# A change to a kernel

A Trainium2 kernel in Tile. Each change is traced through the code before it is run; then its result is given, and at the end why.

## The inputs

From the reference program:

~~~python
D_MODEL = 1024
BATCH = 1
SEQ = 256
DEPTH = 1
DEC_BATCH = 1
DEC_SEQ = 2048
PAST_LEN = 128
GRID_W = 64
WIN_ROWS = 8
WIN_COLS = 16
NA_HEADS = 8
NA_HEAD_DIM = D_MODEL // 16
NA_WIDTH = NA_HEADS * NA_HEAD_DIM
F_GROUPS = 8
F_GROUP_DIM = D_MODEL // 16
F_WIDTH = F_GROUPS * F_GROUP_DIM
MIX_WIDTH = NA_WIDTH + F_WIDTH
IN_WIDTH = 4 * NA_WIDTH + 2 * F_WIDTH
Q_BLOCK_COLS = 16
N_COL_BLOCKS = GRID_W // Q_BLOCK_COLS
K_SLAB_COLS = 2 * Q_BLOCK_COLS
RMS_EPS = 1e-6
NEG_INF = -1e30
kernel_name = 'hybrid_na_fourier_encoder'
_drawn_inputs = setup_inputs
def setup_inputs(seed: int = 0) -> dict:
    key = jax.random.key(seed)
    ks = jax.random.split(key, 12)
    f32 = jnp.float32
    nrm = lambda k, shp: jax.random.normal(k, shp, f32)
    return {
        'x_prompt': nrm(ks[0], (BATCH, SEQ, D_MODEL)),
        'x_sample': nrm(ks[1], (DEC_BATCH, DEC_SEQ, D_MODEL)),
        'w_in': nrm(ks[2], (DEPTH, D_MODEL, IN_WIDTH)) * D_MODEL ** -0.5,
        'rpb': nrm(ks[3], (DEPTH, NA_HEADS, 2 * WIN_ROWS - 1, 2 * WIN_COLS - 1)) * 0.5,
        'w_fourier': nrm(ks[4], (DEPTH, F_WIDTH, F_WIDTH)) * F_WIDTH ** -0.5,
        'b_fourier': nrm(ks[5], (DEPTH, F_WIDTH)) * 0.01,
        'g_pre': 1.0 + 0.1 * nrm(ks[6], (DEPTH, D_MODEL)),
        'g_na': 1.0 + 0.1 * nrm(ks[7], (DEPTH, NA_WIDTH)),
        'g_f': 1.0 + 0.1 * nrm(ks[8], (DEPTH, F_WIDTH)),
        'w_out': nrm(ks[9], (DEPTH, MIX_WIDTH, D_MODEL)) * MIX_WIDTH ** -0.5,
        'g_post': 1.0 + 0.1 * nrm(ks[10], (DEPTH, D_MODEL)),
    }
def setup_inputs(seed=0):
    import zlib
    import numpy as np
    out = dict(_drawn_inputs(seed))
    spreads = {}
    factors = {'b_fourier': 7.811}
    for name, (base, spread) in spreads.items():
        noise = np.random.default_rng([zlib.crc32(name.encode()), seed]).standard_normal(out[name].shape)
        drawn = base * np.exp(spread * noise) if base else spread * noise
        out[name] = __import__('jax').numpy.asarray(drawn.astype(out[name].dtype))
    for name, factor in factors.items():
        out[name] = (out[name] * factor).astype(out[name].dtype)
    return out
~~~

## The kernel

This version passes the check below.

~~~python
from collections import deque
from contextlib import ExitStack
import numpy as np
import concourse.bacc as bacc
import concourse.bass as bass
import concourse.tile as tile
from concourse import mybir
from concourse.bass_utils import run_bass_kernel_spmd
F32 = mybir.dt.float32
F32R = mybir.dt.float32r
I32 = mybir.dt.int32
AF = mybir.ActivationFunctionType
ALU = mybir.AluOpType
PSUM = bass.MemoryType.PSUM
DRAM = bass.MemoryType.DRAM
TP, TS = 256, 2048
T = TP + TS
D = 1024
KC = 8
NA = 512
EPS = 1e-6
BIG = 1e30
NCOL = 1154
NG = 9
ORDER = [0, 1, 8, 2, 3, 4, 5, 6, 7]
LAG = 3
FS = 9
FN = 5
YB = 3
FR = 4
FR0 = 3
AS = 12
MA = 20
WL = 13
XP = range(3, 14, 2)
AR = 13
WS0 = 1
PB = 3
WB = 3
EB = 4
MEND = 118
MAN = {mybir.EngineType.Activation, mybir.EngineType.DVE, mybir.EngineType.Pool, mybir.EngineType.SP}
def constants():
    c = {}
    c["ident"] = np.eye(128, dtype=np.float32)
    n1 = np.arange(128)
    f1 = np.zeros((128, 128))
    for k1 in range(64):
        f1[:, 2 * k1] = np.cos(2 * np.pi * ((k1 * n1) % 128) / 128)
        f1[:, 2 * k1 + 1] = np.sin(2 * np.pi * ((k1 * n1) % 128) / 128) if k1 else (-1.0) ** n1
    c["f1"] = f1
    nrm = 1.0 / np.sqrt(2048 * 64)
    n2 = np.arange(16)
    d = np.zeros((128, 16, 128))
    for g in range(16):
        for kl in range(4):
            k1 = 4 * g + kl
            for k2 in range(16):
                if k1:
                    k = k1 + 128 * k2
                elif k2 < 8:
                    k = 128 * k2
                else:
                    k = 64 + 128 * (k2 - 8)
                co = np.cos(2 * np.pi * ((n2 * k) % 2048) / 2048) * nrm
                si = np.sin(2 * np.pi * ((n2 * k) % 2048) / 2048) * nrm
                ca = k2 * 4 + kl
                cb = 64 + ca
                r0 = (kl * 2) * 16 + n2
                r1 = (kl * 2 + 1) * 16 + n2
                if k1:
                    d[r0, g, ca] = co
                    d[r1, g, ca] = -si
                    d[r0, g, cb] = si
                    d[r1, g, cb] = co
                else:
                    r = r0 if k2 < 8 else r1
                    d[r, g, ca] = co
                    d[r, g, cb] = si
    c["d2"] = d
    dn = np.zeros((128, 2))
    dn[:16, 0] = ((-1.0) ** n2) * nrm
    c["dnyq"] = dn
    n = np.arange(256)[:, None]
    k = np.arange(129)[None, :]
    ang = 2 * np.pi * ((n * k) % 256) / 256
    f256 = np.concatenate([np.cos(ang), np.sin(ang)], axis=1) / np.sqrt(256 * 64)
    c["f256"] = f256.reshape(2, 128, 258).transpose(1, 0, 2)
    j = np.arange(64)
    a64 = 2 * np.pi * ((j[:, None] * j[None, :]) % 64) / 64
    cs = np.zeros((128, 2, 128))
    for b in range(2):
        s = slice(64 * b, 64 * b + 64)
        cs[s, 0, s] = np.cos(a64)
        cs[s, 1, s] = np.sin(a64)
    c["cs"] = cs
    cm = np.zeros((128, 2, 40))
    for p in range(128):
        cc = 31 - p % 32
        for b in range(2):
            qc = 32 * b + cc
            ws = min(max(qc - 8, 0), 48)
            kc = 24 * b + np.arange(40)
            cm[p, b] = np.where((kc >= ws) & (kc < ws + 16), 0.0, BIG)
    c["cmask"] = cm.reshape(128, 80)
    rm = np.zeros((128, 11))
    for p in range(128):
        rr = p // 32
        i = np.arange(11)
        rm[p] = np.where((i - rr >= 0) & (i - rr < 8), 0.0, BIG)
    c["rmask"] = rm
    return {k: np.ascontiguousarray(v.astype(np.float32)) for k, v in c.items()}
def layout(inp):
    a = {}
    x = np.concatenate([inp["x_prompt"].reshape(TP, D), inp["x_sample"].reshape(TS, D)], 0)
    a["xn"] = x
    a["xt"] = x.reshape(18, 128, KC, 128).transpose(0, 3, 2, 1)
    w = inp["w_in"][0].reshape(KC, 128, 6, 512)
    q, k, v, za, u, zf = [w[:, :, i] for i in range(6)]
    a["wvu"] = np.stack([m[:, :, h * 256:(h + 1) * 256].reshape(2, 4, 128, 256).transpose(0, 2, 1, 3)
                         for m in (v, u) for h in range(2)])
    a["wz"] = np.stack([m[:, :, h * 128:(h + 1) * 128].transpose(1, 0, 2) for m in (zf, za, k, q) for h in range(4)])
    rpb = inp["rpb"][0]
    rp = np.zeros((4, 8, 12, 79), rpb.dtype)
    for rr in range(4):
        rp[rr, :, :, 24:55] = rpb[:, 3 - rr:15 - rr, :]
    a["rp"] = rp.reshape(4, 96, 79)
    a["wf"] = inp["w_fourier"][0].reshape(4, 128, 512).transpose(1, 0, 2)
    a["bf"] = inp["b_fourier"][0].reshape(4, 128).T
    a["gpre"] = inp["g_pre"][0].reshape(KC, 128).T
    a["gmix"] = np.concatenate([inp["g_na"][0], inp["g_f"][0]]).reshape(8, 128).T
    a["wo"] = inp["w_out"][0].reshape(2, 4, 128, D)
    a["gpost"] = inp["g_post"][0].reshape(1, D)
    return {k: np.ascontiguousarray(v) for k, v in a.items()}
def pbc(ap, n=128):
    return bass.AP(tensor=ap.tensor, offset=ap.offset, ap=[[0, n]] + [list(d) for d in ap.ap[1:]])
def newton(nc, y, s, t):
    if y.shape[-1] == 1:
        nc.vector.scalar_tensor_tensor(out=t, in0=y, scalar=s, in1=y, op0=ALU.mult, op1=ALU.mult)
    else:
        nc.vector.tensor_tensor(out=t, in0=y, in1=y, op=ALU.mult)
        nc.vector.tensor_tensor(out=t, in0=t, in1=s, op=ALU.mult)
    nc.vector.tensor_scalar(t, t, -0.5, 1.5, ALU.mult, ALU.add)
def rsqrt_act(nc, pool, dst, ssum, n, scale):
    s = pool.tile([128, n], F32, tag="rs", name="rs")
    nc.vector.tensor_scalar(s, ssum, scale, EPS, ALU.mult, ALU.add)
    y = pool.tile([128, n], F32, tag="ry", name="ry")
    nc.scalar.activation(y, s, AF.Sqrt)
    nc.vector.reciprocal(y, y)
    t = pool.tile([128, n], F32, tag="rt", name="rt")
    newton(nc, y, s, t)
    nc.vector.tensor_tensor(out=dst, in0=y, in1=t, op=ALU.mult)
def rsqrt_dve(nc, pool, dst, ssum, n, scale):
    s = pool.tile([128, n], F32, tag="ds", name="ds")
    nc.vector.tensor_scalar(s, ssum, scale, EPS, ALU.mult, ALU.add)
    i = pool.tile([128, n], I32, tag="di", name="di")
    nc.vector.tensor_scalar(i, s.bitcast(I32), 1, None, ALU.logical_shift_right)
    nc.vector.tensor_scalar(i, i, -1, 0x5F3759DF, ALU.mult, ALU.add)
    y = i.bitcast(F32)
    t = pool.tile([128, n], F32, tag="dt", name="dt")
    for k in range(3):
        newton(nc, y, s, t)
        o = dst if k == 2 else pool.tile([128, n], F32, tag="dy%d" % k, name="dy")
        nc.vector.tensor_tensor(out=o, in0=y, in1=t, op=ALU.mult)
        y = o
def mm3(nc, out, lh, ll, rh, rl, first, last):
    nc.tensor.matmul(out, lh, rh, start=first, stop=False)
    nc.tensor.matmul(out, lh, rl, start=False, stop=False)
    nc.tensor.matmul(out, ll, rh, start=False, stop=last)
def build(tc, A, O):
    nc = tc.nc
    es = ExitStack()
    es.enter_context(tc.manual_schedule(engines={mybir.EngineType.PE}))
    cst = es.enter_context(tc.tile_pool(name="cst", bufs=1))
    dr = es.enter_context(tc.tile_pool(name="dr", bufs=1, space=DRAM))
    qD = dr.tile([4, 2, 64, 2, T], F32, name="qD")
    kD = dr.tile([4, 2, 64, 2, T], F32, name="kD")
    vD = dr.tile([2, 36, 32, 512], F32, name="vD")
    zD = dr.tile([2, 512, T], F32, name="zD")
    ZD = dr.tile([128, 16, 512], F32, name="ZD")
    uD = dr.tile([TP, 512], F32, name="uD")
    invD = dr.tile([1, T], F32, name="invD")
    sD = dr.tile([1, T], F32, name="sD")
    oD = dr.tile([T, D], F32, name="oD")
    yD = dr.tile([2, 4, 128, T], F32, name="yD")
    woD = dr.tile([2, 2, 4, 128, D], F32, name="woD")
    ident = cst.tile([128, 128], F32, name="ident")
    ones = cst.tile([128, 1], F32, name="ones")
    nc.vector.memset(ones, 1.0)
    gpre = cst.tile([128, KC], F32, name="gpre")
    gpq = cst.tile([128, KC], F32, name="gpq")
    gmix = cst.tile([128, KC], F32, name="gmix")
    bfs = cst.tile([128, 4], F32, name="bfs")
    invt = cst.tile([128, 18], F32, name="invt")
    invu = cst.tile([128, 16], F32, name="invu")
    invf = cst.tile([128, 18], F32, name="invf")
    inva = cst.tile([128, 18], F32, name="inva")
    dnyq = cst.tile([128, 2], F32, name="dnyq")
    cm = cst.tile([128, 2, 40], F32, name="cm")
    rmask = cst.tile([128, 11], F32, name="rmask")
    pf = ExitStack()
    gp = pf.enter_context(tc.tile_pool(name="gp", bufs=NG))
    ph = ExitStack()
    hp = ph.enter_context(tc.tile_pool(name="hp", bufs=1))
    st = ph.enter_context(tc.tile_pool(name="st", bufs=2))
    ps = ph.enter_context(tc.tile_pool(name="psA", bufs=5, space=PSUM))
    hH = hp.tile([128, KC, T], F32R, name="hH")
    hL = hp.tile([128, KC, T], F32R, name="hL")
    inv_bc = hp.tile([128, T], F32, name="inv_bc")
    def gt(shape, dtype, name):
        return gp.tile(shape, dtype, tag="g", name=name)
    def load(shape, src, name):
        t = gt(shape, F32, name)
        nc.sync.dma_start(t, src)
        return t
    def split(raw, shape, g, eng):
        eng.tensor_tensor(out=raw, in0=raw, in1=g.unsqueeze(2).to_broadcast(shape), op=ALU.mult)
        wh = gt(shape, F32R, "wh")
        nc.scalar.copy(wh, raw)
        wl = gt(shape, F32R, "wl")
        nc.vector.tensor_tensor(out=wl, in0=raw, in1=wh.bitcast(F32), op=ALU.subtract)
        return wh, wl
    WS = [128, 4, 256]
    def load_vu(i):
        return [load(WS, A["wvu"][i, j], "wr") for j in range(2)]
    def split_vu(raws, eng):
        return [split(raws[j], WS, gpre[:, 4 * j:4 * j + 4], eng) for j in range(2)]
    def xload(c):
        return load([128, KC, 128], A["xt"][c], "xr")
    man = ExitStack()
    man.enter_context(tc.manual_schedule(engines=MAN))
    warm = cst.tile([128, 1], F32, name="warm")
    nc.scalar.activation(warm, ones, AF.Sqrt)
    raws = [gt(WS, F32, "wr")]
    nc.sync.dma_start(raws[0][:, :2], A["wvu"][0, 0][:, :2])
    nc.sync.dma_start(gpre, A["gpre"])
    xs = [gt([128, KC, 128], F32, "xr")]
    nc.sync.dma_start(xs[0][:, :4], A["xt"][0][:, :4])
    nc.sync.dma_start(raws[0][:, 2:], A["wvu"][0, 0][:, 2:])
    nc.sync.dma_start(xs[0][:, 4:], A["xt"][0][:, 4:])
    raws.append(load(WS, A["wvu"][0, 1], "wr"))
    xs.append(xload(1))
    w = []
    for j in range(2):
        wh = gt(WS, F32R, "wh")
        wl = gt(WS, F32R, "wl")
        w.append((wh, wl))
    ws = [w]
    def split0(j, ks):
        wh, wl = w[j]
        for k in ks:
            g = gpre[:, 4 * j + k:4 * j + k + 1]
            nc.scalar.activation(wh[:, k], raws[j][:, k], AF.Copy, scale=g)
            nc.vector.scalar_tensor_tensor(out=wl[:, k], in0=raws[j][:, k], scalar=g, in1=wh[:, k].bitcast(F32),
                                           op0=ALU.mult, op1=ALU.subtract)
    def x_split(c):
        cs = slice(c * 128, c * 128 + 128)
        for ks in (slice(0, 4), slice(4, 8)) if c == 0 else (slice(0, 8),):
            nc.scalar.copy(hH[:, ks, cs], xs[c][:, ks])
            (nc.gpsimd if c in XP else nc.vector).tensor_tensor(out=hL[:, ks, cs], in0=xs[c][:, ks],
                                                                in1=hH[:, ks, cs].bitcast(F32), op=ALU.subtract)
            if c == 0:
                split0(ks.start // 4, (2, 3) if ks.start == 0 else range(4))
    def x_square(c):
        xr = xs[c]
        nc.scalar.activation(xr, xr, AF.Square)
        sq = st.tile([128, 128], F32, tag="sq", name="sq", bufs=4)
        nc.vector.tensor_reduce(out=sq, in_=xr.rearrange("p k t -> p t k"), axis=mybir.AxisListType.X, op=ALU.add)
        return sq
    def proj_tok(out, cols, w):
        for k in range(KC):
            wh, wl = w[k // 4]
            mm3(nc, out, hH[:, k, cols], hL[:, k, cols], wh[:, k % 4, :], wl[:, k % 4, :], k == 0, k == KC - 1)
    def v_mm(c):
        t = c % 18
        p = ps.tile([128, 256], F32, tag="pz" if c % 7 > 4 else "mm", name="pv", bufs=2 if c % 7 > 4 else 5)
        proj_tok(p, slice(t * 128, t * 128 + 128), ws[c // 18])
        return p
    def v_out(c, p):
        half, t = divmod(c, 18)
        o = st.tile([128, 512], F32, tag="f", name="vo", bufs=3)
        nc.scalar.activation(o[:, :256], p, AF.Copy, scale=invt[:, t:t + 1])
        for r in range(2):
            nc.sync.dma_start(vD[:, 2 * t + r, :, half * 256:half * 256 + 256], o[64 * r:64 * r + 64, :256])
    f1 = st.tile([128, 128], F32, name="f1", bufs=1)
    f1h = st.tile([128, 128], F32R, name="f1h", bufs=1)
    f1l = st.tile([128, 128], F32R, name="f1l", bufs=1)
    split0(0, (0, 1))
    sqs_, vps = {}, {}
    x_split(0)
    x_split(1)
    xs.append(xload(2))
    xs.append(xload(3))
    sqs_[0] = x_square(0)
    pst = None
    for c in range(36):
        if c + 2 < 18:
            x_split(c + 2)
            if c + 4 < 18:
                xs.append(xload(c + 4))
        vps[c] = v_mm(c)
        if 3 <= c <= 19 and c % 2 == 1:
            rsqrt_act(nc, st, invt[:, c - 3:c - 1], pst, 2, 1.0 / D)
        if c + 1 < 18:
            sqs_[c + 1] = x_square(c + 1)
        if c % 2 == 0 and 2 <= c <= 18:
            pst = ps.tile([128, 2], F32, tag="st", name="pst", bufs=1)
            for j in range(2):
                nc.tensor.matmul(pst[:, j:j + 1], sqs_.pop(c - 2 + j), ones, start=True, stop=True)
        if 3 <= c:
            v_out(c - 3, vps.pop(c - 3))
        if c == 19:
            nc.sync.dma_start(invD.rearrange("o (t p) -> p (o t)", p=128), invt)
            nc.sync.dma_start(invu, invD[0:1, TP:].rearrange("o (p n) -> p (o n)", n=16))
            nc.sync.dma_start(inv_bc, pbc(invD[0:1, :]))
        if c == 7:
            for t, n in ((ident, "ident"), (gmix, "gmix"), (bfs, "bf"), (dnyq, "dnyq"), (rmask, "rmask"), (f1, "f1")):
                nc.sync.dma_start(t, A[n])
            nc.sync.dma_start(cm, A["cmask"].rearrange("p (b x) -> p b x", b=2))
        if c == 10:
            nc.vector.tensor_scalar(gpq, gpre, -0.125, None, ALU.mult)
            nc.scalar.copy(f1h, f1)
            nc.vector.tensor_tensor(out=f1l, in0=f1, in1=f1h.bitcast(F32), op=ALU.subtract)
        if c == WL:
            raws = load_vu(1)
            ws.append([])
        if c in (WL + 2, WL + 3):
            j = c - WL - 2
            ws[1].append(split(raws[j], WS, gpre[:, 4 * j:4 * j + 4], nc.gpsimd))
        if c == MA:
            man.close()
        if c == 21:
            raws = load_vu(2)
    for c in (33, 34, 35):
        v_out(c, vps.pop(c))
    pend = []
    def u_stage1(n2, half, uh, ul):
        pz = ps.tile([128, 256], F32, tag="pz", name="pz", bufs=2)
        mm3(nc, pz, f1h, f1l, uh[:, :256], ul[:, :256], True, True)
        z = st.tile([128, 512], F32, tag="f", name="z", bufs=3)
        nc.vector.tensor_copy(z[:, :256], pz)
        nc.sync.dma_start(ZD[:, n2, half * 256:half * 256 + 256], z[:, :256])
    BS = [128, KC, 128]
    for half in range(2):
        w = split_vu(raws, nc.gpsimd)
        if half == 0:
            raws = load_vu(3)
        hs = slice(half * 256, half * 256 + 256)
        for t in range(2):
            p = ps.tile([128, 256], F32, tag="mm", name="pu")
            proj_tok(p, slice(t * 128, t * 128 + 128), w)
            o = st.tile([128, 512], F32, tag="f", name="uo", bufs=3)
            nc.scalar.activation(o[:, :256], p, AF.Copy, scale=invt[:, t:t + 1])
            nc.sync.dma_start(uD[t * 128:t * 128 + 128, hs], o[:, :256])
        for n2 in range(16):
            p = ps.tile([128, 256], F32, tag="mm", name="pu")
            proj_tok(p, slice(TP + n2, T, 16), w)
            uf = st.tile([128, 512], F32, tag="f", name="uf", bufs=3)
            nc.scalar.activation(uf[:, :256], p, AF.Copy, scale=invu[:, n2:n2 + 1])
            uh = st.tile([128, 512], F32R, tag="fh", name="uh", bufs=2)
            nc.scalar.copy(uh[:, :256], uf[:, :256])
            ul = st.tile([128, 256], F32R, tag="ul", name="ul", bufs=1)
            nc.vector.tensor_tensor(out=ul, in0=uf[:, :256], in1=uh[:, :256].bitcast(F32), op=ALU.subtract)
            if pend:
                u_stage1(*pend.pop())
            pend.append((n2, half, uh, ul))
        if half == 1:
            nraw = load(BS, A["wz"][0], "wr")
            nw = split(nraw, BS, gpre, nc.gpsimd)
    u_stage1(*pend.pop())
    CH = [slice(0, 256)] + [slice(TP + 512 * i, TP + 512 * i + 512) for i in range(4)]
    for b in range(16):
        kind, blk = divmod(b, 4)
        wh, wl = nw
        if b < 15:
            nw = split(load(BS, A["wz"][b + 1], "wr"), BS, gpq if b + 1 >= 12 else gpre, nc.gpsimd)
        hf, c = divmod(b // 2, 4)
        if b % 2 == 0:
            wraw = load([128, D], A["wo"][hf, c], "wr")
        else:
            g = gmix[:, hf * 4 + c:hf * 4 + c + 1]
            oh = gt([128, D], F32R, "wh")
            nc.scalar.activation(oh, wraw, AF.Copy, scale=g)
            ol = gt([128, D], F32R, "wl")
            nc.vector.scalar_tensor_tensor(out=ol, in0=wraw, scalar=g, in1=oh.bitcast(F32), op0=ALU.mult,
                                           op1=ALU.subtract)
            nc.sync.dma_start(woD[hf, 0, c], oh.bitcast(F32))
            nc.sync.dma_start(woD[hf, 1, c], ol.bitcast(F32))
        rows = slice(blk * 128, blk * 128 + 128)
        for cs in CH:
            n = cs.stop - cs.start
            p = ps.tile([128, 512], F32, tag="mm", name="pz")
            for k in range(KC):
                mm3(nc, p[:, :n], wh[:, k, :], wl[:, k, :], hH[:, k, cs], hL[:, k, cs], k == 0, k == KC - 1)
            f = st.tile([128, 512], F32, tag="f", name="f", bufs=3)
            if kind < 3:
                nc.vector.tensor_tensor(out=f[:, :n], in0=p[:, :n], in1=inv_bc[:, cs], op=ALU.mult)
            else:
                nat = lambda a, i: a.rearrange("p (a r b c) -> p a r b c", r=4, b=2, c=32)[:, :, :, i, :]
                for i in range(2):
                    nc.vector.tensor_tensor(
                        out=f[:, :n].rearrange("p (a b r c) -> p a b r c", b=2, r=4, c=32)[:, :, i, :, ::-1],
                        in0=nat(p[:, :n], i), in1=nat(inv_bc[:, cs], i), op=ALU.mult)
            if kind < 2:
                nc.scalar.activation(f[:, :n], f[:, :n], AF.Silu)
                nc.sync.dma_start(zD[kind, rows, cs], f[:, :n])
            else:
                dst = kD if kind == 2 else qD
                fh = st.tile([128, 512], F32R, tag="fh", name="fh", bufs=2)
                nc.scalar.copy(fh[:, :n], f[:, :n])
                nc.gpsimd.tensor_tensor(out=f[:, :n].bitcast(F32R), in0=f[:, :n], in1=fh[:, :n].bitcast(F32),
                                        op=ALU.subtract)
                for i, src in enumerate((fh[:, :n].bitcast(F32), f[:, :n])):
                    nc.sync.dma_start(dst[blk, i, :, :, cs].rearrange("d h t -> h d t"), src)
    def load_z(gq):
        r = []
        for j in range(2):
            z = gt([128, 2, 512], F32, "zg")
            for i in range(2):
                g8 = (gq * 4 + 2 * j + i) * 8
                nc.sync.dma_start(z[:, i, :], ZD[g8:g8 + 8].rearrange("o n c -> (o n) c"))
            r += [z[:, 0, :], z[:, 1, :]]
        return r
    def load_d(j):
        return load([128, 8, 128], A["d2"][:, 8 * j:8 * j + 8, :], "d2")
    zgs = [load_z(0)]
    d2 = [load_d(0)]
    zgs.append(load_z(1))
    d2.append(load_d(1))
    ph.close()
    kp0 = es.enter_context(tc.tile_pool(name="kp0", bufs=1, side="right"))
    tp = es.enter_context(tc.tile_pool(name="tp", bufs=1, side="right"))
    jl = es.enter_context(tc.tile_pool(name="jl", bufs=3, side="right"))
    pq_ = ExitStack()
    sqp = pq_.enter_context(tc.tile_pool(name="sqp", bufs=1, side="right"))
    sqs = sqp.tile([128, T], F32, name="sqs")
    ab = pf.enter_context(tc.tile_pool(name="ab", bufs=1))
    pss = es.enter_context(tc.tile_pool(name="psS", bufs=2, space=PSUM))
    ptb = [pss.tile([128, 512], F32, name=f"ptb{i}", bufs=1) for i in range(2)]
    for x in ptb:
        nc.vector.memset(x, 0.0)
    ps = pf.enter_context(tc.tile_pool(name="psF", bufs=3, space=PSUM))
    pg = ExitStack()
    sm = pg.enter_context(tc.tile_pool(name="smF", bufs=1))
    f256 = sm.tile([128, 2, 258], F32, name="f256")
    nc.sync.dma_start(f256, A["f256"])
    up = sm.tile([128, 2, 512], F32, name="up")
    nc.sync.dma_start(up, uD.rearrange("(t p) c -> p t c", p=128))
    cs2 = sm.tile([128, 2, 128], F32, name="cs2")
    nc.sync.dma_start(cs2, A["cs"])
    wf = sm.tile([128, 4, 512], F32, name="wf")
    nc.sync.dma_start(wf, A["wf"])
    AB = []
    for c in range(4):
        th = ab.tile([128, 2, NCOL], F32R, name=f"abh{c}")
        tl = ab.tile([128, 2, NCOL], F32R, name=f"abl{c}")
        AB.append((th, tl))
    def split_ps(dh, dl, src):
        nc.scalar.copy(dh, src)
        nc.vector.tensor_tensor(out=dl, in0=src, in1=dh.bitcast(F32), op=ALU.subtract)
    def stage2(gq, zg, c):
        th, tl = AB[c]
        p = ps.tile([128, 4, 128], F32, tag="b", name="pab")
        for g in range(4):
            nc.tensor.matmul(p[:, g, :], zg[g][:, c * 128:c * 128 + 128], d2[gq // 2][:, (gq % 2) * 4 + g, :],
                             start=True, stop=True)
        for m in range(2):
            src = p[:, :, m * 64:m * 64 + 64].rearrange("p g (k l) -> p g k l", l=4)
            v = lambda a: a[:, m, :1024].rearrange("p (k q g l) -> p q g k l", k=16, q=4, g=4)[:, gq]
            split_ps(v(th), v(tl), src)
        if gq == 0:
            p = ps.tile([128, 2], F32, tag="a", name="pny")
            nc.tensor.matmul(p, zg[0][:, c * 128:c * 128 + 128], dnyq, start=True, stop=True)
            split_ps(th[:, :, 1024:1025], tl[:, :, 1024:1025], p.unsqueeze(2))
        if gq == 2:
            p = ps.tile([128, 2, 129], F32, tag="a", name="pup")
            for t in range(2):
                nc.tensor.matmul(p.rearrange("p m n -> p (m n)"), up[:, t, c * 128:c * 128 + 128], f256[:, t, :],
                                 start=t == 0, stop=t == 1)
            split_ps(th[:, :, 1025:1154], tl[:, :, 1025:1154], p)
    PQ = []
    def pq(m):
        th, tl = [], []
        for c in range(4):
            if c % 2 == 0:
                h = gt([128, 2, 512], F32R, "pqh")
                l = gt([128, 2, 512], F32R, "pql")
            p = ps.tile([128, 512], F32, tag="a", name="ppq")
            nc.tensor.matmul(p, cs2[:, m, :], wf[:, c, :], start=True, stop=True)
            split_ps(h[:, c % 2, :], l[:, c % 2, :], p)
            th.append(h[:, c % 2, :])
            tl.append(l[:, c % 2, :])
        PQ.append((th, tl))
    for gq in range(4):
        for c in range(4):
            stage2(gq, zgs[gq], c)
        if gq < 2:
            zgs.append(load_z(gq + 2))
        if gq == 2:
            pq(0)
    pq(1)
    pg.close()
    def load_k(pool, pr, nq=4):
        kk, jobs = [], []
        n = 2 * T // nq
        for i in range(2):
            t = pool.tile([128, 2, T], F32R, tag="k%d" % i, name="kt")
            kk.append(t.rearrange("p h (r c) -> p h r c", c=64))
            for q in range(nq):
                src = kD[pr, i].rearrange("d h t -> d (h t)")[:, q * n:q * n + n]
                src = bass.AP(tensor=src.tensor, offset=src.offset, ap=[[0, 2]] + [list(x) for x in src.ap])
                dst = t.rearrange("p h t -> p (h t)")[:, q * n:q * n + n].bitcast(F32)
                jobs.append((dst, src))
        return kk, jobs
    def load_t(pr):
        tt = tp.tile([128, 2, 2, 480], F32, tag="tt", name="tt")
        jobs = []
        R = A["rp"]
        for b in range(2):
            for rr in range(4):
                src = bass.AP(tensor=R.tensor, offset=R.offset + (rr * 96 + pr * 24) * 79 + (8 if b == 0 else 0),
                              ap=[[1, 32], [79, 24], [1, 40]])
                jobs.append((tt[32 * rr:32 * rr + 32, b].rearrange("p h (i x) -> p (h i) x", x=40), src))
        return tt, jobs
    def mask_t(tt, b, h):
        v = tt[:, b, h].rearrange("p (i x) -> p i x", x=40)
        nc.gpsimd.tensor_tensor(out=v, in0=cm[:, b].unsqueeze(1).to_broadcast([128, 12, 40]), in1=v,
                                op=ALU.subtract)
    def mask_i(ti, tt, b, h):
        nc.gpsimd.tensor_tensor(out=ti[:, b, h].rearrange("p (i x) -> p i x", x=40),
                                in0=tt[:, b, h, :440].rearrange("p (i x) -> p i x", x=40),
                                in1=rmask.unsqueeze(2).to_broadcast([128, 11, 40]), op=ALU.add)
    vmain = {}
    def get_v(pr, key):
        if (pr, key) not in vmain:
            t = jl.tile([128, 2, 128], F32, tag="vm", name="vm", bufs=6)
            blk = key % 9
            nc.sync.dma_start(t, vD[:, 4 * blk:4 * blk + 4, :, pr * 128:pr * 128 + 128]
                              .rearrange("b r c e -> (r c) b e"))
            vmain[pr, key] = t
        return vmain[pr, key]
    def units_of(pr):
        units = []
        for rb in ORDER:
            if rb == 0:
                g = dict(k0=0, nr=4, t0=4, blks=[0])
            elif rb == 1:
                g = dict(k0=4, nr=8, t0=4, blks=[1, 2])
            elif rb == 8:
                g = dict(k0=28, nr=8, t0=0, blks=[7 + 9, 8 + 9])
            else:
                g = dict(k0=4 * rb - 4, nr=11, t0=0, blks=[rb - 1, rb, rb + 1])
            g["rb"] = rb
            g["pr"] = pr
            for b in range(2):
                for h in range(2):
                    units.append((g, b, h))
        return units
    def prep(g):
        rb, pr = g["rb"], g["pr"]
        cs = slice(pr * 128, pr * 128 + 128)
        ts = slice(rb * 256, rb * 256 + 256)
        q = jl.tile([128, 2, 256], F32R, tag="q", name="q", bufs=3)
        nc.sync.dma_start(q.bitcast(F32), qD[pr, :, :, :, ts].rearrange("i d h t -> (i d) h t"))
        g["q"] = q
        g["v"] = [get_v(pr, x) for x in g["blks"]]
        ve = jl.tile([88, 2, 128], F32, tag="ve", name="ve", bufs=3)
        for b in range(2):
            c0 = 0 if b == 0 else 24
            nc.sync.dma_start(ve[:8 * g["nr"], b, :], vD[1 - b, g["k0"]:g["k0"] + g["nr"], c0:c0 + 8, cs])
        g["ve"] = ve
        za = jl.tile([128, 256], F32, tag="za", name="za", bufs=3)
        nc.sync.dma_start(za, zD[1, cs, ts])
        g["za"] = za
    U = [units_of(pr) for pr in range(4)]
    knext, jobs = load_k(kp0, 0, 2)
    for d, x in jobs:
        nc.sync.dma_start(d, x)
    ttn, jobs = load_t(0)
    tin = tp.tile([128, 2, 2, 440], F32, tag="ti", name="ti")
    for d, x in jobs:
        nc.sync.dma_start(d, x)
    for b in range(2):
        for h in range(2):
            mask_t(ttn, b, h)
            mask_i(tin, ttn, b, h)
    prep(U[0][0][0])
    prep(U[0][4][0])
    pg = ExitStack()
    sm = pg.enter_context(tc.tile_pool(name="smY", bufs=2))
    sqy = pq_.enter_context(tc.tile_pool(name="sqy", bufs=1, side="right"))
    m0 = sm.tile([128, 1], F32, name="m0", bufs=1)
    for e in range(4):
        Y = sqy.tile([128, T], F32, tag="Y", name="Y", bufs=1)
        for ti in range(3):
            n = 386 if ti == 2 else 384
            cs = slice(384 * ti, 384 * ti + n)
            p1 = ps.tile([128, 512], F32, tag="a", name="py1")
            p2 = ps.tile([128, 512], F32, tag="b", name="py2")
            es_ = slice(e * 128, e * 128 + 128)
            for m, p in ((0, p1), (1, p2)):
                for c in range(4):
                    mm3(nc, p[:, :n], PQ[m][0][c][:, es_], PQ[m][1][c][:, es_],
                        AB[c][0][:, m, cs], AB[c][1][:, m, cs], c == 0, c == 3)
            t1 = sm.tile([128, 386], F32, tag="t1", name="t1", bufs=3)
            nc.scalar.activation(t1[:, :n], p1[:, :n], AF.Identity, bias=bfs[:, e:e + 1])
            if e == 0 and ti == 0:
                nc.scalar.activation(m0, t1[:, 0:1], AF.Exp, scale=0.0)
            def comb(out, sl, op, view=None):
                a, b = t1[:, sl], p2[:, sl]
                if view is not None:
                    a, b = view(a), view(b)
                nc.vector.tensor_tensor(out=out, in0=a, in1=b, op=op)
            nk = 4 if ti == 2 else 6
            k20 = 6 * ti
            v3 = lambda a: a.rearrange("p (k l) -> p k l", l=64)
            l0 = 1 if ti else 0
            Y3 = Y[:, TP:].rearrange("p (k l) -> p k l", l=128)
            comb(Y3[:, k20:k20 + nk, l0:64], slice(0, nk * 64), ALU.subtract, lambda a: v3(a)[:, :, l0:64])
            kend = 15 - k20 - nk
            comb(Y3[:, 15 - k20:kend if kend >= 0 else None:-1, 127:64:-1], slice(0, nk * 64), ALU.add,
                 lambda a: v3(a)[:, :, 1:64])
            Yt = Y[:, TP:].rearrange("p (k l) -> p k l", l=64)
            col = lambda a: a.rearrange("p (k l) -> p k l", l=64)[:, :, 0:1]
            if ti == 0:
                comb(Yt[:, 30:20:-2, 0:1], slice(64, 384), ALU.add, col)
            elif ti == 1:
                comb(Yt[:, 12:16:2, 0:1], slice(0, 128), ALU.subtract, col)
                comb(Yt[:, 20:16:-2, 0:1], slice(0, 128), ALU.add, col)
                comb(Yt[:, 1:9:2, 0:1], slice(128, 384), ALU.subtract, col)
                comb(Yt[:, 31:23:-2, 0:1], slice(128, 384), ALU.add, col)
            else:
                comb(Yt[:, 9:17:2, 0:1], slice(0, 256), ALU.subtract, col)
                comb(Yt[:, 23:15:-2, 0:1], slice(0, 256), ALU.add, col)
                comb(Y[:, TP + 1024:TP + 1025], slice(256, 257), ALU.subtract)
                comb(Y[:, 0:129], slice(257, 386), ALU.subtract)
                comb(Y[:, 255:128:-1], slice(258, 385), ALU.add)
        nc.sync.dma_start(yD[1, e], Y)
        for i in range(3):
            ts = slice(i * 768, i * 768 + 768)
            if e == 0:
                nc.scalar.activation(sqs[:, ts], Y[:, ts], AF.Square)
            elif e < 3:
                sq = sm.tile([128, 768], F32, tag="sqf", name="sqf", bufs=2)
                nc.scalar.activation(sq, Y[:, ts], AF.Square)
                nc.gpsimd.tensor_tensor(out=sqs[:, ts], in0=sqs[:, ts], in1=sq, op=ALU.add)
    pg.close()
    pf.close()
    ET = mybir.EngineType
    order = ExitStack()
    order.enter_context(tc.manual_schedule(engines=MAN))
    pt = ExitStack()
    jp = pt.enter_context(tc.tile_pool(name="jp", bufs=2))
    sm = pt.enter_context(tc.tile_pool(name="smA", bufs=2))
    ps = pt.enter_context(tc.tile_pool(name="psT", bufs=1, space=PSUM))
    ysq = sm.tile([128, T], F32, name="ysq", bufs=1)
    wo1 = sm.tile([128, 2, 4, D], F32R, name="wo1", bufs=1)
    gpb = sm.tile([128, D], F32, name="gpb", bufs=1)
    def f_norm(j):
        if j == 0:
            fn.append(ps.tile([128, 128], F32, tag="pv", name="pna", bufs=2))
        for t in range(6 * j, 6 * j + 6):
            nc.tensor.matmul(fn[0][:, t:t + 1], sqs[:, t * 128:t * 128 + 128], ones, start=True, stop=True)
        if j == 2:
            rsq_ops(invf, fn[0][:, :18], 18, 1.0 / 512, None)
    tiles = [{"t": t, "half": 1} for t in range(18)]
    tiles += [{"t": 2 * rb + j, "half": 0} for rb in ORDER for j in range(2)]
    for a, b in zip(tiles, tiles[1:]):
        a["next"], b["prev"] = b, a
    def ys_load(d):
        t, half = d["t"], d["half"]
        ts = slice(t * 128, t * 128 + 128)
        n = 4 if half else 3
        d["raw"] = sm.tile([128, 4, 128], F32, tag="yr", name="yr")
        nc.sync.dma_start(d["raw"][:, :n], yD[half, :n, :, ts].rearrange("c p t -> p c t"))
        if half:
            d["z"] = sm.tile([128, 4, 128], F32, tag="yz", name="yz", bufs=1)
            nc.sync.dma_start(d["z"], zD[0, :, ts].rearrange("(c p) t -> p c t", p=128))
    def ys_mul(d):
        if d["half"]:
            nc.gpsimd.tensor_tensor(out=d["raw"], in0=d["raw"], in1=d["z"], op=ALU.mult)
    def ys_split(d):
        n = 4 if d["half"] else 3
        h = sm.tile([128, 4, 128], F32R, tag="yh", name="yh")
        l = sm.tile([128, 4, 128], F32R, tag="yl", name="yl")
        d["h"], d["l"] = h, l
        nc.scalar.copy(h[:, :n], d["raw"][:, :n])
        nc.vector.tensor_tensor(out=l[:, :n], in0=d["raw"][:, :n], in1=h[:, :n].bitcast(F32), op=ALU.subtract)
        if "last" in d:
            ys_last(d)
    def ys_last(d):
        h, l, src = d["h"], d["l"], d["last"]
        nc.scalar.copy(h[:, 3], src)
        nc.vector.tensor_tensor(out=l[:, 3], in0=src, in1=h[:, 3].bitcast(F32), op=ALU.subtract)
    def ox_load(d):
        t = d["t"]
        tr = slice(t * 128, t * 128 + 128)
        d["of"] = sm.tile([128, D], F32, tag="of", name="of2")
        nc.sync.dma_start(d["of"], oD[tr, :])
        d["xt"] = sm.tile([128, D], F32, tag="xt", name="xt")
        nc.sync.dma_start(d["xt"], A["xn"][tr, :])
    def f_evac(d, n, p):
        t = d["t"]
        if n == 0:
            d["o"] = sm.tile([128, D], F32, tag="xt", name="ofs")
        o = d["o"]
        ns = slice(n * 512, n * 512 + 512)
        if n:
            nc.scalar.activation(o[:, ns], p, AF.Copy, scale=invf[:, t:t + 1])
            nc.sync.dma_start(oD[t * 128:t * 128 + 128, :], o)
        else:
            nc.vector.tensor_scalar(o[:, ns], p, invf[:, t:t + 1], None, ALU.mult)
    def a_norm(rb):
        p = ps.tile([128, 128], F32, tag="pv", name="pna", bufs=2)
        for j in range(2):
            t = 2 * rb + j
            nc.tensor.matmul(p[:, j:j + 1], ysq[:, t * 128:t * 128 + 128], ones, start=True, stop=True)
        rsq_ops(inva[:, 2 * rb:2 * rb + 2], p[:, :2], 2, 1.0 / 512, None)
        dq.append(lambda: normed.add(rb))
    def a_evac(d, n, p):
        t = d["t"]
        tr = slice(t * 128, t * 128 + 128)
        if n == 0:
            d["sa"] = sm.tile([128, 4], F32, tag="sa", name="sa")
        of, xt, sa = d["of"], d["xt"], d["sa"]
        ns = slice(n * 512, n * 512 + 512)
        nc.vector.scalar_tensor_tensor(out=of[:, ns], in0=p, scalar=inva[:, t:t + 1], in1=of[:, ns],
                                       op0=ALU.mult, op1=ALU.add)
        jk = sm.tile([128, 512], F32, tag="jk", name="jk", bufs=1)
        nc.scalar.activation(jk, of[:, ns], AF.Square, accum_out=sa[:, n:n + 1])
        nc.gpsimd.tensor_tensor(out=of[:, ns], in0=of[:, ns], in1=gpb[:, ns], op=ALU.mult)
        if n == 0:
            d["open"] = True
            dq.append(lambda: nc.vector.tensor_scalar(sa[:, 2:3], sa[:, 0:1], 1.0 / D, EPS, ALU.mult, ALU.add))
        else:
            rsq_ops(sa[:, 3:4], sa[:, 1:2], 1, 1.0 / D, sa[:, 2:3])
            for x in range(2):
                dq.append(lambda x=x: a_out(d, x))
    def a_out(d, x):
        t = d["t"]
        tr = slice(t * 128, t * 128 + 128)
        of, xt, sa = d["of"], d["xt"], d["sa"]
        ns = slice(512 * x, 512 * x + 512)
        if True:
            nc.vector.scalar_tensor_tensor(out=xt[:, ns], in0=of[:, ns], scalar=sa[:, 3:4], in1=xt[:, ns],
                                           op0=ALU.mult, op1=ALU.add)
            nc.sync.dma_start(O["yo"][tr, ns], xt[:, ns])
        if x:
            del d["open"]
    fq = deque((d, n) for d in tiles for n in range(2))
    cur = []
    dq = deque()
    normed = set()
    fn = []
    an = deque()
    def dstep(k=2):
        while k and dq:
            dq.popleft()()
            k -= 1
    def rsq_ops(dst, ssum, n, scale, add):
        V = nc.vector
        c = {}
        def first():
            c["s"] = sm.tile([128, n], F32, tag="ds%d" % n, name="ds")
            c["i"] = sm.tile([128, n], I32, tag="di%d" % n, name="di")
            c["t"] = sm.tile([128, n], F32, tag="dt%d" % n, name="dt")
            c["y"] = c["i"].bitcast(F32)
            if n == 1:
                V.scalar_tensor_tensor(out=c["s"], in0=ssum, scalar=scale, in1=add, op0=ALU.mult, op1=ALU.add)
            else:
                V.tensor_scalar(c["s"], ssum, scale, EPS, ALU.mult, ALU.add)
        def half_step(k):
            y, s, t = c["y"], c["s"], c["t"]
            if k == 0:
                if n == 1:
                    V.scalar_tensor_tensor(out=t, in0=y, scalar=s, in1=y, op0=ALU.mult, op1=ALU.mult)
                else:
                    V.tensor_tensor(out=t, in0=y, in1=y, op=ALU.mult)
            elif k == 1:
                V.tensor_tensor(out=t, in0=t, in1=s, op=ALU.mult)
            elif k == 2:
                V.tensor_scalar(t, t, -0.5, 1.5, ALU.mult, ALU.add)
            else:
                o = dst if k == 4 else sm.tile([128, n], F32, tag="dy%d" % n, name="dy")
                V.tensor_tensor(out=o, in0=y, in1=t, op=ALU.mult)
                c["y"] = o
        if n == 1:
            dq.append(first)
        else:
            first()
        dq.append(lambda: V.tensor_scalar(c["i"], c["s"].bitcast(I32), 1, None, ALU.logical_shift_right))
        dq.append(lambda: V.tensor_scalar(c["i"], c["i"], -1, 0x5F3759DF, ALU.mult, ALU.add))
        for r in range(3):
            for k in (0, 2, 3 + (r == 2)) if n == 1 else (0, 1, 2, 3 + (r == 2)):
                dq.append(lambda k=k: half_step(k))
    def fill(k):
        while k > 0:
            if not cur:
                if not fq:
                    return
                d, n = fq[0]
                if n == 0 and not d["half"] and "last" not in d:
                    return
                fq.popleft()
                e = d.get("next")
                if n == 0 and e:
                    ys_mul(e)
                    if "next" in e:
                        ys_load(e["next"])
                elif e:
                    ys_split(e)
                    dstep()
                    if not e["half"]:
                        while "open" in d["prev"]:
                            dstep()
                        ox_load(e)
                cur.append([d, n, 0, ps.tile([128, 512], F32, tag="po", name="po", bufs=2)])
            d, n, j, p = cur[0]
            half, t = d["half"], d["t"]
            ns = slice(n * 512, n * 512 + 512)
            c, x = divmod(j, 3)
            wh, wl = WO[half]
            lh = d["l"] if x == 2 else d["h"]
            rh = wl if x == 1 else wh
            nc.tensor.matmul(p, lh[:, c], rh[:, c, ns], start=j == 0, stop=j == 11)
            k -= 1
            cur[0][2] += 1
            if j == 11:
                cur.pop()
                while not half and t // 2 not in normed:
                    if not dq:
                        a_norm(an.popleft()[0])
                    dstep()
                (f_evac if half else a_evac)(d, n, p)
    cnt = [0]
    def scores(u):
        g, b, h = u["g"], u["b"], u["h"]
        nr = g["nr"]
        n = nr * 40
        kh, kl = KK[u["pr"]]
        s = ps.tile([128, 440], F32, tag="s", name="s", bufs=2)
        ql = g["q"][:, h, 128 * b:128 * b + 128]
        ks = (slice(None), h, slice(g["k0"], g["k0"] + nr), slice(24 * b, 24 * b + 40))
        nc.tensor.matmul(s[:, :n], ql, kh[ks], start=True, stop=False)
        nc.tensor.matmul(s[:, :n], ql, kl[ks], start=False, stop=True)
        w = jp.tile([128, 440], F32, tag="w", name="w", bufs=WB)
        m = jp.tile([128, 4], F32, tag="m", name="m", bufs=4)
        tv = TI[u["pr"]][:, b, h, :] if nr == 11 else TT[u["pr"]][:, b, h, g["t0"] * 40:g["t0"] * 40 + n]
        nc.vector.tensor_tensor_reduce(out=w[:, :n], in0=s[:, :n], in1=tv, scale=1.0, scalar=3.0e38,
                                       op0=ALU.add, op1=ALU.min, accum_out=m[:, 0:1])
        dstep()
        nc.scalar.activation(w[:, :n], w[:, :n], AF.Exp, bias=m[:, 0:1], scale=-1.0, accum_out=m[:, 1:2])
        u["w"], u["m"] = w, m
    def soft(u):
        w, m, nr = u["w"], u["m"], u["g"]["nr"]
        n = nr * 40
        nc.vector.reciprocal(m[:, 2:3], m[:, 1:2])
        dstep()
        e = jp.tile([128, 440], F32, tag="e", name="e", bufs=EB)
        w3 = w[:, :n].rearrange("p (i x) -> p i x", x=40)
        nm = nr * 32
        x0, xe = (0, 32) if u["b"] == 0 else (8, 0)
        nc.gpsimd.tensor_scalar(e[:, :nm].rearrange("p (i x) -> p i x", x=32), w3[:, :, x0:x0 + 32],
                                m[:, 2:3], 1.0, ALU.mult, ALU.mult)
        nc.gpsimd.tensor_scalar(e[:, nm:n].rearrange("p (i x) -> p i x", x=8), w3[:, :, xe:xe + 8],
                                m[:, 2:3], 1.0, ALU.mult, ALU.mult)
        u["e"] = e
    def chunks(g):
        nr = g["nr"]
        res = []
        for j, v in enumerate(g["v"]):
            res.append((128 * j, min(128, nr * 32 - 128 * j), v))
        res.append((nr * 32, nr * 8, g["ve"]))
        return res
    def transp(u):
        p = ptb[cnt[0] % 2]
        ch = chunks(u["g"])
        for j, (c0, nk, v) in enumerate(ch):
            nc.tensor.transpose(p[:nk, j * 128:j * 128 + 128], u["e"][:, c0:c0 + nk], ident)
        o = jp.tile([128, 512], F32, tag="pt", name="pt", bufs=PB)
        n = len(ch) * 128
        if cnt[0] % 2 or (u["pr"] == 3 and cnt[0] % 8):
            nc.scalar.copy(o[:, :n], p[:, :n])
        else:
            nc.vector.tensor_copy(o[:, :n], p[:, :n])
        dstep()
        cnt[0] += 1
        u["pt"] = o
    def pv(u0, u1):
        g, b, pr = u1["g"], u1["b"], u1["pr"]
        p = ps.tile([128, 128], F32, tag="pv", name="pv", bufs=2)
        ch = chunks(g)
        for j, (c0, nk, v) in enumerate(ch):
            for h, u in ((0, u0), (1, u1)):
                hs = slice(64 * h, 64 * h + 64)
                nc.tensor.matmul(p[hs, :], v[:nk, b, hs], u["pt"][:nk, j * 128:j * 128 + 128],
                                 start=j == 0, stop=j == len(ch) - 1)
        rb = g["rb"]
        r3 = lambda a: a.rearrange("p (r c) -> p r c", c=64)[:, :, 32 * b:32 * b + 32]
        ts = slice(rb * 256, rb * 256 + 256)
        p3 = p.rearrange("p (r c) -> p r c", c=32)[:, :, ::-1]
        if b == 0:
            g["y"] = jp.tile([128, 256], F32, tag="y", name="y", bufs=YB)
        nc.vector.tensor_tensor(out=r3(g["y"]), in0=p3, in1=r3(g["za"]), op=ALU.mult)
        dstep()
        if pr == 0:
            nc.scalar.activation(r3(ysq[:, ts]), p3, AF.Square)
        else:
            sq = jp.tile([128, 4, 32], F32, tag="sqa", name="sqa", bufs=2)
            nc.scalar.activation(sq, p3, AF.Square)
            nc.gpsimd.tensor_tensor(out=r3(ysq[:, ts]), in0=r3(ysq[:, ts]), in1=sq, op=ALU.add)
        if b == 1:
            if pr < 3:
                nc.sync.dma_start(yD[0, pr, :, ts], g["y"])
            else:
                for d in tiles[18:]:
                    if d["t"] // 2 == rb:
                        d["last"] = g["y"][:, (d["t"] % 2) * 128:(d["t"] % 2) * 128 + 128]
                        if "h" in d:
                            ys_last(d)
                an.append((rb, s))
    UU = [dict(pr=pr, g=g, b=b, h=h) for pr in range(4) for g, b, h in U[pr]]
    NU = len(UU) // 4
    WO = {1: (wo1[:, 0], wo1[:, 1])}
    KK = {0: knext}
    TT, TI = {0: ttn}, {0: tin}
    jobs, tjobs = [], []
    sq3 = pq_.enter_context(tc.tile_pool(name="sq3", bufs=1, side="right")).tile([128, T], F32, name="sq3")
    for s in range(len(UU) + LAG + 2):
        pr, i = divmod(s, NU)
        if s < len(UU):
            u = UU[s]
            if s + 8 < len(UU) and u["b"] == 0 and u["h"] == 0:
                prep(UU[s + 8]["g"])
        if pr < 3:
            if i == (FN + 3 if pr == 0 else 4):
                if pr == 0:
                    pq_.close()
                    kp1 = pt.enter_context(tc.tile_pool(name="kp1", bufs=1, side="right"))
                KK[pr + 1], jobs = load_k(kp0 if pr % 2 else kp1, pr + 1, 8)
            if jobs and (i % 2 == 1 or pr == 0 and i > 20):
                nc.sync.dma_start(*jobs.pop(0))
            if i == 13:
                TT[pr + 1], tjobs = load_t(pr + 1)
            if tjobs and i % 2 == 0:
                nc.sync.dma_start(*tjobs.pop(0))
        if pr == 0 and WS0 <= i < WS0 + 4:
            for x in range(2):
                nc.sync.dma_start(wo1[:, x, i - WS0].bitcast(F32), woD[1, x, i - WS0])
        if s == 0:
            ys_load(tiles[0])
        if s == FS - 2:
            ys_mul(tiles[0])
            ys_load(tiles[1])
        if s == MEND:
            order.close()
        if s == NU:
            nc.sync.dma_start(gpb, pbc(A["gpost"]))
        if s == 3 * NU:
            kt = [kp0.tile([128, 2, T], F32R, tag="k%d" % x, name="kt") for x in range(2)]
            WO[0] = [k.rearrange("p h t -> p (h t)")[:, :4 * D].rearrange("p (c n) -> p c n", c=4) for k in kt]
        if pr == 3 and i < 8:
            nc.sync.dma_start(WO[0][i % 2][:, i // 2].bitcast(F32), woD[0, i % 2, i // 2])
        if s < len(UU):
            scores(u)
        if 0 < s <= len(UU):
            soft(UU[s - 1])
        if s == FS - 1:
            ys_split(tiles[0])
        if pr == 0 and FN - 4 <= i < FN - 1:
            ts = slice((i + 4 - FN) * 768, (i + 5 - FN) * 768)
            nc.scalar.activation(sq3[:, ts], Y[:, ts], AF.Square)
        if pr == 0 and FN - 3 <= i < FN:
            ts = slice((i + 3 - FN) * 768, (i + 4 - FN) * 768)
            nc.vector.tensor_tensor(out=sqs[:, ts], in0=sqs[:, ts], in1=sq3[:, ts], op=ALU.add)
        if pr == 0 and FN <= i < FN + 3:
            f_norm(i - FN)
        if s >= FS:
            fill((FR if s % 4 else FR0) if s < 3 * NU + AS else AR)
        if an and an[0][1] < s:
            a_norm(an.popleft()[0])
        j = s - LAG
        if 0 <= j < len(UU):
            transp(UU[j])
        j = s - LAG - 1
        if 0 <= j < len(UU) and UU[j]["h"] == 1:
            pv(UU[j - 1], UU[j])
        if s == FN + 3:
            dstep(99)
        if pr < 3 and 31 <= i < 35:
            mask_t(TT[pr + 1], (i - 31) // 2, (i - 31) % 2)
        if 0 < pr < 4 and i in (2, 4, 6, 8):
            if i == 2:
                TI[pr] = tp.tile([128, 2, 2, 440], F32, tag="ti", name="ti")
            x = i // 2 - 1
            mask_i(TI[pr], TT[pr], x // 2, x % 2)
    while fq or cur:
        fill(12)
    dstep(99)
    pt.close()
    es.close()
def kernel(**inputs):
    arrays = {**layout({k: np.asarray(v) for k, v in inputs.items()}), **constants()}
    nc = bacc.Bacc("TRN2", target_bir_lowering=False, num_devices=1)
    A = {k: nc.dram_tensor(k, v.shape, mybir.dt.from_np(v.dtype), kind="ExternalInput").ap()
         for k, v in arrays.items()}
    O = {"yo": nc.dram_tensor("yo", (T, D), F32, kind="ExternalOutput").ap()}
    with tile.TileContext(nc) as tc:
        build(tc, A, O)
    r = run_bass_kernel_spmd(nc, [arrays], core_ids=[0])
    y = np.asarray(r.results[0]["yo"])
    return y[:TP].reshape(1, TP, D), y[TP:].reshape(1, TS, D)
~~~

## The check

Each version is built for the chip and then run in the instruction-level simulator with its race detector on. The run must end, and the outputs must be finite and agree with the reference within bounds. A version can fail by a data race, a semaphore race, a deadlock, NaN or inf, wrong values, a read of memory that it has not written, or a refusal by the build. The simulator fills memory that was never written with NaN and refuses most reads of bytes that still belong to an earlier tile. Tile gives a tile its slot at its first write; tiles of one tag take their slots in the order in which the code first writes them, while other ready work may be reordered; a deadlock over slots is found when the kernel is built.

## Change 1, to the kernel above

~~~diff
--- before.py
+++ after.py
@@ -439,7 +439,7 @@
     ptb = [pss.tile([128, 512], F32, name=f"ptb{i}", bufs=1) for i in range(2)]
     for x in ptb:
         nc.vector.memset(x, 0.0)
-    ps = pf.enter_context(tc.tile_pool(name="psF", bufs=3, space=PSUM))
+    ps = es.enter_context(tc.tile_pool(name="psF", bufs=3, space=PSUM))
     pg = ExitStack()
     sm = pg.enter_context(tc.tile_pool(name="smF", bufs=1))
     f256 = sm.tile([128, 2, 258], F32, name="f256")
@@ -460,7 +460,8 @@
         nc.vector.tensor_tensor(out=dl, in0=src, in1=dh.bitcast(F32), op=ALU.subtract)
     def stage2(gq, zg, c):
         th, tl = AB[c]
-        p = ps.tile([128, 4, 128], F32, tag="b", name="pab")
+        x = (gq * 4 + c) % 3 == 2
+        p = ps.tile([128, 4, 128], F32, tag="c" if x else "b", name="pab", bufs=1 if x else 2)
         for g in range(4):
             nc.tensor.matmul(p[:, g, :], zg[g][:, c * 128:c * 128 + 128], d2[gq // 2][:, (gq % 2) * 4 + g, :],
                              start=True, stop=True)
@@ -596,7 +597,7 @@
             n = 386 if ti == 2 else 384
             cs = slice(384 * ti, 384 * ti + n)
             p1 = ps.tile([128, 512], F32, tag="a", name="py1")
-            p2 = ps.tile([128, 512], F32, tag="b", name="py2")
+            p2 = ps.tile([128, 512], F32, tag="b", name="py2", bufs=2)
             es_ = slice(e * 128, e * 128 + 128)
             for m, p in ((0, p1), (1, p2)):
                 for c in range(4):
@@ -652,13 +653,12 @@
     pt = ExitStack()
     jp = pt.enter_context(tc.tile_pool(name="jp", bufs=2))
     sm = pt.enter_context(tc.tile_pool(name="smA", bufs=2))
-    ps = pt.enter_context(tc.tile_pool(name="psT", bufs=1, space=PSUM))
     ysq = sm.tile([128, T], F32, name="ysq", bufs=1)
     wo1 = sm.tile([128, 2, 4, D], F32R, name="wo1", bufs=1)
     gpb = sm.tile([128, D], F32, name="gpb", bufs=1)
     def f_norm(j):
         if j == 0:
-            fn.append(ps.tile([128, 128], F32, tag="pv", name="pna", bufs=2))
+            fn.append(ps.tile([128, 128], F32, tag="c", name="pna", bufs=1))
         for t in range(6 * j, 6 * j + 6):
             nc.tensor.matmul(fn[0][:, t:t + 1], sqs[:, t * 128:t * 128 + 128], ones, start=True, stop=True)
         if j == 2:
@@ -711,7 +711,7 @@
         else:
             nc.vector.tensor_scalar(o[:, ns], p, invf[:, t:t + 1], None, ALU.mult)
     def a_norm(rb):
-        p = ps.tile([128, 128], F32, tag="pv", name="pna", bufs=2)
+        p = ps.tile([128, 128], F32, tag="c", name="pna", bufs=1)
         for j in range(2):
             t = 2 * rb + j
             nc.tensor.matmul(p[:, j:j + 1], ysq[:, t * 128:t * 128 + 128], ones, start=True, stop=True)
@@ -814,7 +814,7 @@
                         while "open" in d["prev"]:
                             dstep()
                         ox_load(e)
-                cur.append([d, n, 0, ps.tile([128, 512], F32, tag="po", name="po", bufs=2)])
+                cur.append([d, n, 0, ps.tile([128, 512], F32, tag="b", name="po", bufs=2)])
             d, n, j, p = cur[0]
             half, t = d["half"], d["t"]
             ns = slice(n * 512, n * 512 + 512)
@@ -838,7 +838,7 @@
         nr = g["nr"]
         n = nr * 40
         kh, kl = KK[u["pr"]]
-        s = ps.tile([128, 440], F32, tag="s", name="s", bufs=2)
+        s = ps.tile([128, 440], F32, tag="a", name="s", bufs=3)
         ql = g["q"][:, h, 128 * b:128 * b + 128]
         ks = (slice(None), h, slice(g["k0"], g["k0"] + nr), slice(24 * b, 24 * b + 40))
         nc.tensor.matmul(s[:, :n], ql, kh[ks], start=True, stop=False)
@@ -888,7 +888,7 @@
         u["pt"] = o
     def pv(u0, u1):
         g, b, pr = u1["g"], u1["b"], u1["pr"]
-        p = ps.tile([128, 128], F32, tag="pv", name="pv", bufs=2)
+        p = ps.tile([128, 128], F32, tag="c", name="pv", bufs=1)
         ch = chunks(g)
         for j, (c0, nk, v) in enumerate(ch):
             for h, u in ((0, u0), (1, u1)):
~~~

### Trace

1. The hunks in order.
 - Pool `psF` (PSUM, default `bufs=3`) is entered on `es` instead of `pf`, so it outlives `pf.close()`.
 - `stage2`: `pab` takes tag `c` (`bufs=1`) when `(gq * 4 + c) % 3 == 2`, else tag `b` (`bufs=2`).
 - `py2`: tag `b`, now `bufs=2`.
 - Pool `psT` is gone; the name `ps` still means `psF` in the attention phase.
 - `f_norm`: `pna` moves from tag `pv` (2 slots) to tag `c` (1 slot).
 - `a_norm`: `pna` likewise to `c`, 1 slot.
 - `fill`: `po` moves from tag `po` (2) to tag `b` (2).
 - `scores`: `s` moves from tag `s` (2) to tag `a` (3).
 - `pv`: `p` moves from tag `pv` (2) to tag `c` (1).

2. Bank total. `psS` holds `ptb0` and `ptb1`, 2 banks. `psF` now holds `a` 3, `b` 2, `c` 1, which is 6. The sum is 8, and the PSUM page of the Trainium skill gives 8 banks of 2 KiB per partition. The largest tile in each tag is 512 fp32 = 2048 bytes, one bank. Within each tag the counts agree: `pny`, `pup`, `ppq`, `py1` use the default 3 and `s` asks for 3; `pab`, `py2`, `po` ask for 2; `pab`, `pna`, `pv` in `c` ask for 1. Space closes.

3. Does the pool lifetime break a stack order? `psF` is entered on `es` after `psS`. At the end `pt.close()` runs, then `es.close()`, which leaves `psF` before `psS`. `pf.close()` now closes only `ab` and `gp`, and no PSUM pool lies above them. `psA` was closed by `ph.close()` before `psS` was entered. This order is sound.

4. Are the names right? In `stage2` the local `x` is a bool used only in the `ps.tile` line; the inner lambda takes `a`. `ps` is a variable of `build`, and the helpers read it when called. With the `psT` assignment removed it is still `psF`, which is open. No stale pool is reached.

5. `stage2` on the `b`/`c` slots. Trips 0, 1 use `b`, trip 2 uses `c`, trips 3, 4 use `b`, trip 5 uses `c`; the last, trip 15, has 15 % 3 = 0 and uses `b`. Each `pab` is written by four matmuls and read by both `split_ps` calls in the same call, before the next `pab` is created. A tile that waits for a slot waits only on ScalarE and VectorE reads already traced. Nothing circular is here.

6. The Y phase. `p1` has 3 slots and `p2` 2. Each pair is filled and consumed by `t1` and the `comb` calls of the same trip. With two `b` slots trip 2 waits for trip 0's combs, which depend on trip 0's matmuls and on nothing of trip 2. That closes too.

7. Now tag `c` in the main loop: do two live tiles ever need its one slot? With `FN = 5`, the line `if pr == 0 and FN <= i < FN + 3: f_norm(i - FN)` runs `f_norm(0)` at s=5, `f_norm(1)` at s=6 and `f_norm(2)` at s=7. Only j=0 creates the tile, `fn.append(ps.tile(... tag="c" ... bufs=1))`. It is first written at s=5 by the matmuls for columns 0 to 5; columns 6 to 11 come at s=6 and 12 to 17 at s=7. Its reader is `rsq_ops(invf, fn[0][:, :18], 18, ...)` at j=2, where `first()` runs at once because n is 18. So this tile is live from s=5 to s=7.

8. When does `pv` run? The guard is `j = s - LAG - 1` with `LAG = 3` and `UU[j]["h"] == 1`. The units go (b,h) = (0,0), (0,1), (1,0), (1,1). At s=4, j=0 has h=0, so none. At s=5, j=1 has h=1, so `pv(UU[0], UU[1])` runs in the same trip, after `f_norm(0)` in the text. It creates `ps.tile([128, 128], F32, tag="c", name="pv", bufs=1)` and writes it with matmuls. At s=6, j=2 has h=0. At s=7, j=3 has h=1 and `pv` runs again.

9. The PE sequence is therefore: `f_norm(0)` matmuls (c slot taken), transposes of UU[2], `pv` matmuls at s=5 (c slot needed), scores at s=6, `f_norm(1)` matmuls, transposes of UU[3], scores at s=7, `f_norm(2)` matmuls. The `pv` tile can have the slot only after the `fn` tile's release, which depends on every accessor, including the matmuls of s=6 and s=7 and the VectorE read at s=7.

10. Could the scheduler put those `f_norm` matmuls ahead of `pv`? `es.enter_context(tc.manual_schedule(engines={mybir.EngineType.PE}))` holds TensorE to program order for the whole build, and `order` adds Activation, DVE, Pool and SP over this stretch. The `pv` matmul stands before `f_norm(1)` on PE and waits for it through the slot. That is a cycle: `pv` waits on the release, the release waits on `f_norm(1)`, and `f_norm(1)` is behind `pv` on the same queue.

11. Did the old code have room? Tag `pv` had two slots: `fn` in one and the s=5 `pv` in the other. The s=7 `pv` came after `f_norm(2)` and its reader in text, so any slot it needed could be freed. The single slot removes exactly that margin.

12. The remaining users. `a_norm` creates its `pna`, runs two matmuls, and `first()` reads it at once since n is 2, so it is complete before the following `pv`. Each `pv` tile is read by the `tensor_tensor` and the Square within `pv`. `po` has at most one open accumulation in `cur`, so two `b` slots suffice. `s` is read by `tensor_tensor_reduce` inside `scores`. `start=True` groups in separate banks do not clear one another. `pv` writes h=0 and h=1 to different quadrants, which the PSUM page treats as independent zero regions; that is unchanged.

13. Weighing: space, names, pool nesting and the tags `a` and `b` all hold. The one fault is tag `c` with one slot, where the `fn` tile spans s=5 to s=7 and a `pv` tile is first written at s=5 in fixed PE order. It does not depend on timing, and a slot cycle is found when the kernel is built, before any value could be compared. The forecast is a deadlock.

Verdict before the run: it deadlocks (chance of passing: 3 in 100).

### Result

The version deadlocked.

~~~text
DeadlockException: Deadlock detected!
Tile pv_6360 (needed by I-6361, InstMatmult from kernel.py::896) is waiting for a slot of tag 'c' of pool 'psF' (bufs=1); all of that tag's slots are held by pna_6349.
Tile ve_6315 (needed by I-6316, InstDMACopy from kernel.py::571) is waiting for a slot of tag 've' (without tag= or offset=, a tile's tag is its name) of pool 'jl' (bufs=3); all of that tag's slots are held by ve_5770, ve_5781, ve_6247.
If the tiles on a line above must be live at the same time, raise bufs= for their tag or give some of them another tag.
  line 1008, in kernel: with tile.TileContext(nc) as tc:
~~~

## Trying a fix

Steps 7 to 10 found this: `pna_6349` is `f_norm`'s tile, holding the one slot of tag `c`; `pv_6360` is the first `pv` tile, waiting for it. The `ve` line is likely downstream. Tag `b` is idle between `py2` and `po`, so `pna` can live there.

~~~diff
--- before.py
+++ after.py
@@ -659,5 +659,5 @@
     def f_norm(j):
         if j == 0:
-            fn.append(ps.tile([128, 128], F32, tag="c", name="pna", bufs=1))
+            fn.append(ps.tile([128, 128], F32, tag="b", name="pna", bufs=2))
         for t in range(6 * j, 6 * j + 6):
             nc.tensor.matmul(fn[0][:, t:t + 1], sqs[:, t * 128:t * 128 + 128], ones, start=True, stop=True)
~~~

The `f_norm` tile takes a `b` slot at s=5 and is read at s=7, while `fill` opens its first `po` only at s=9, so nothing in `b` has to pass it. Tag `c` then serves only `pab`, `pv` and the `pna` of `a_norm`, each read before the next is created. Banks stay at 3+2+1+2=8. The remaining risk is a second fault that the deadlock hid, which seems small. Chance of passing: 93 in 100.

The patched version passed the check.

The run confirms, in the simulator only and not on a chip, that the `f_norm` tile builds and computes correctly on tag `b`, and that no second fault was hidden. The patch cures the fault: the slot cycle is gone, `pv` keeps its single `c` slot, and no order is added. It gives up only the placement of the `f_norm` tile on `c`, and no overlap that the code shows, since `po` first needs `b` at s=9. No other place needs mending.

## Why change 1 failed

The rule that decides the case: a tile that already holds a slot, and that has an access still to come behind another tile's first write on an engine held to written order, cannot share a single slot with that tile. It comes from the message, which names all slots of the tag as held while a later tile waits, and from `tc.manual_schedule(engines={mybir.EngineType.PE})`. Before the change, tag `pv` had two slots, one for `pna` and one for the `pv` tile of s=5.

On a chip. The build stops while the instructions are being ordered, so no program exists and nothing reaches a chip.

The trace in hindsight. The forecast of a deadlock was right. Steps 7 to 10 decided it, and recounted they agree with the code. Step 10 reads the effect of `manual_schedule` from its name, and the message is consistent with that reading. The trace did not foresee the second line, about `ve`. It is a consequence: the fourth `ve` tile, from `prep` at s=4, needs the first group's slot, whose last reader is the `pv` of s=7, behind the blocked one. What steps 2 to 6 and 12 settled (space, nesting, tags `a` and `b`, `a_norm`) is supported by the patched version, which keeps those lines and passed in the simulator.

To carry over. When a change merges PSUM tags or cuts `bufs`, find for each tile on the tag its first write and its last access. Then check each first write on the tag that finds all `bufs` slots held: no access that must come before a slot is freed may stand behind that write on an engine held to written order.
